# A change to a kernel

A Trainium2 kernel in raw Bass. Each change is traced through the code before it is run; then its result is given, and at the end why.

## The inputs

From the reference program:

~~~python
D_MODEL = 1024
BATCH = 1
SEQ = 1024
DEPTH = 1
CHUNK = 64
Q_BLOCK = 128
D_MIX = D_MODEL
GLA_WIDTH = D_MIX // 2
GLA_HEADS = 4
GLA_DV = GLA_WIDTH // GLA_HEADS
GLA_DK = GLA_DV // 2
GLA_LOWRANK = 16
GLA_TAU = 16.0
DIFF_WIDTH = D_MIX - GLA_WIDTH
DIFF_HEADS = 4
DIFF_DV = DIFF_WIDTH // DIFF_HEADS
DIFF_DQK = DIFF_DV // 2
ROPE_DIM = DIFF_DQK // 4
ROPE_THETA = 500000.0
MEM_LEN = 256
CROSS_HEADS = 4
CROSS_DH = D_MODEL // CROSS_HEADS
EPS = 1e-6
GLA_QK = GLA_HEADS * GLA_DK
DIFF_QK = DIFF_HEADS * 2 * DIFF_DQK
IN_SPLITS = (GLA_QK, GLA_QK, GLA_WIDTH, GLA_WIDTH, GLA_LOWRANK,
             DIFF_QK, DIFF_QK, DIFF_WIDTH, DIFF_WIDTH)
D_IN = 2 * GLA_QK + 2 * GLA_WIDTH + GLA_LOWRANK + 2 * DIFF_QK + 2 * DIFF_WIDTH
kernel_name = "hybrid_gla_diffattn_parallel_heads"
_drawn_inputs = setup_inputs
def setup_inputs(seed: int = 0) -> dict:
    key = jax.random.key(seed)
    ks = jax.random.split(key, 24)
    f32 = jnp.float32
    nrm = lambda k, shape, scale: jax.random.normal(k, shape, f32) * scale
    x = jax.random.normal(ks[0], (BATCH, SEQ, D_MODEL), f32)
    mem = jax.random.normal(ks[1], (BATCH, MEM_LEN, D_MODEL), f32)
    start = jax.random.randint(ks[2], (BATCH, 1), 0, 1024, dtype=jnp.int32)
    positions = (start + jnp.arange(SEQ, dtype=jnp.int32)[None, :]).astype(jnp.int32)
    return {
        "x": x,
        "mem": mem,
        "positions": positions,
        "norm_mix_w": 1.0 + nrm(ks[3], (DEPTH, D_MODEL), 0.02),
        "w_in": nrm(ks[4], (DEPTH, D_MODEL, D_IN), D_MODEL ** -0.5),
        "w_alpha2": nrm(ks[5], (DEPTH, GLA_LOWRANK, GLA_QK), GLA_LOWRANK ** -0.5),
        "b_alpha2": nrm(ks[6], (DEPTH, GLA_QK), 0.1),
        "gla_norm_w": 1.0 + nrm(ks[7], (DEPTH, GLA_DV), 0.02),
        "lam_q1": nrm(ks[8], (DEPTH, DIFF_DQK), 0.1),
        "lam_k1": nrm(ks[9], (DEPTH, DIFF_DQK), 0.1),
        "lam_q2": nrm(ks[10], (DEPTH, DIFF_DQK), 0.1),
        "lam_k2": nrm(ks[11], (DEPTH, DIFF_DQK), 0.1),
        "diff_norm_w": 1.0 + nrm(ks[12], (DEPTH, DIFF_DV), 0.02),
        "w_out": nrm(ks[13], (DEPTH, D_MIX, D_MODEL), D_MIX ** -0.5),
        "norm_cross_w": 1.0 + nrm(ks[14], (DEPTH, D_MODEL), 0.02),
        "norm_mem_w": 1.0 + nrm(ks[15], (DEPTH, D_MODEL), 0.02),
        "w_cq": nrm(ks[16], (DEPTH, D_MODEL, D_MODEL), D_MODEL ** -0.5),
        "w_ckv": nrm(ks[17], (DEPTH, D_MODEL, 2 * D_MODEL), D_MODEL ** -0.5),
        "w_co": nrm(ks[18], (DEPTH, D_MODEL, D_MODEL), D_MODEL ** -0.5),
        "final_norm_w": 1.0 + nrm(ks[19], (D_MODEL,), 0.02),
    }
def setup_inputs(seed=0):
    import zlib
    import numpy as np
    out = dict(_drawn_inputs(seed))
    spreads = {}
    factors = {'norm_mix_w': 3.011,
     'b_alpha2': 3.294,
     'gla_norm_w': 7.163,
     'lam_k1': 8.0,
     'lam_q2': 8.0,
     'diff_norm_w': 8.0,
     'norm_cross_w': 8.0,
     'norm_mem_w': 8.0,
     'final_norm_w': 2.838}
    for name, (base, spread) in spreads.items():
        noise = np.random.default_rng([zlib.crc32(name.encode()), seed]).standard_normal(out[name].shape)
        drawn = base * np.exp(spread * noise) if base else spread * noise
        out[name] = __import__('jax').numpy.asarray(drawn.astype(out[name].dtype))
    for name, factor in factors.items():
        out[name] = (out[name] * factor).astype(out[name].dtype)
    return out
~~~

## The kernel

This version passes the check below. Parts that the changes do not touch are left out, as marked.

~~~python
import math
from contextlib import ExitStack
import numpy as np
from concourse import mybir
F32 = mybir.dt.float32
F32R = mybir.dt.float32r
BF16 = mybir.dt.bfloat16
I32 = mybir.dt.int32
U32 = mybir.dt.uint32
ALU = mybir.AluOpType
ACT = mybir.ActivationFunctionType
AX = mybir.AxisListType
P = 128
S, D, M = 1024, 1024, 256
TT, KT, MT = S // P, D // P, M // P
EPS = 1e-6
CH = 64
GH, GDK, GDV, RANK = 4, 64, 128, 16
DH_N, DQK, DV = 4, 64, 128
XH, XD = 4, 256
ROPE, THETA = 16, 500000.0
LAM_INIT = 0.8 - 0.6 * math.exp(0.0)
NPAIR = GH // 2
NCH = S // CH
GLA_STEPS, DIFF_STEPS = NPAIR * TT, DH_N * TT
NEG = -1e30
C_GQ, C_GK, C_GV, C_GG, C_GA, C_DQ = 0, 256, 512, 1024, 1536, 1552
WC = 512
NW = 13
NRAW = 4
NSTAGE = 4
NV = 11
GROUPS = [("gqk",)] + [("gla", p) for p in range(NPAIR)] + [("diff", h) for h in range(DH_N)]
GROUPS += [("ck", 0), ("ck", 1), ("cv", 0), ("cv", 1)] + [("x", p) for p in range(7)]
GROUPS += [("cq", 0), ("cq", 1), ("cq", 0), ("cq", 1)] + [("y", p) for p in range(7)]
NK = [KT // 2 if kind in ("x", "y") else KT for kind, *_ in GROUPS]
W0 = [sum(NK[:g]) for g in range(len(NK) + 1)]
GROUP_AT = [g for g, n in enumerate(NK) for _ in range(n)]
X_GROUP = GROUPS.index(("x", 0))
X_W0, X_END = W0[X_GROUP], W0[X_GROUP + 7]
Y_GROUP = GROUPS.index(("y", 0))
SUM_SLOT = (X_W0 + 11) % NW
OUT_SUMS = ((0, 2), (2, 3), (0, 2, 3), (0, 1, 2, 3))
PRODUCT_WEIGHTS = {"x": ("b0", "s2", "s1", "s3", "s0", "b3", "b1"), "y": ("b0", "b1", "s2", "s1", "s3", "s0", "b3")}
OUT_ADDENDS = [(which, n) for n in range(4) for which in range(4) if n < len(OUT_SUMS[which])]
def weight_slots():
    in_x = [0, 1, 2, 3, 5, 6, 7, 8, 9, 10]
    behind_x = [9, 10, 0, 1, 2, 3, 11, 12, 4, 5, 6, 7, 8]
    slot, before, holder = [], [], {}
    for n in range(W0[-1]):
        if n < X_W0:
            at0 = n
        elif n < X_END:
            at0 = X_W0 + in_x[(n - X_W0) % len(in_x)]
        else:
            at0 = X_W0 + behind_x[(n - X_END) % NW]
        slot.append(at0 % NW)
        before.append(holder.get(at0 % NW, -1))
        holder[at0 % NW] = n
    return slot, before
SLOT, SLOT_BEFORE = weight_slots()
PROJ_SPLIT = [GLA_STEPS + n for n in (1, 2, 3, 4, TT + 4, 2 * TT + 4, 3 * TT + 4)]
SIDE_BANK = [GLA_STEPS + n for n in (1, 3, TT + 4, 2 * TT + 4, 3 * TT + 4)]
def group_stages():
    use = [[("G0", n, k) for n in range(2) for k in range(KT)]]
    use += [[("proj", p * TT + t) for t in range(TT)] for p in range(NPAIR)]
    use += [[("proj", GLA_STEPS + h * TT + t) for t in range(TT)] for h in range(DH_N)]
    use += [[("K", 4 * g + c) for c in range(4)] for g in range(2)]
    use += [[("V", g, m) for m in range(MT)] for g in range(2)]
    use += [[("X", p, t) for t in range(TT // 2)] for p in range(7)]
    asked = [[[("Q", half, 2 * g + c // 2, c % 2) for c in range(4)] for g in range(2)] for half in range(2)]
    mapped = [[("Y", p, t) for t in range(TT // 2)] for p in range(7)]
    return use + [*asked[0], *asked[1], *mapped]
def stages():
    def tr(t):
        return [("tr", t, 0), ("tr", t, 1)]
    def normed(t):
        return [("sq", t), ("scale", t)]
    def busy(part, n):
        return [("busy", part, n)]
    plan = [("zeros",), *normed(0), *normed(1), ("sq", 2), *busy(0, 24), ("tr", 0, 0), ("pos",), ("scale", 2), ("tr", 0, 1)]
    plan += [*busy(1, 2), ("tr", 1, 0), ("vec",), ("tr", 1, 1), *busy(2, 6), ("sq", 3), ("w", 0), ("tr", 2, 0), ("scale", 3)]
    plan += [("tr", 2, 1), *busy(3, 10), ("G0h", 0), ("w", 1), *tr(3), ("G0h", 1), ("w", 2), ("const",)]
    plan += [*normed(4), ("w", 3), *normed(5), ("const2",), ("ga", 0)]
    plan += [("G0", 0, 0), *normed(6), ("G0", 0, 1), ("z", 0), ("w", 4), *normed(7), ("gate", 0), *tr(4)]
    plan += [("w", 5), ("G0", 0, 2), *tr(5), ("w", 6), ("gsum", 0), ("G0", 0, 3), *tr(6), ("w", 7), ("G0", 0, 4), *tr(7)]
    plan += [("gexp", 0), ("G0", 0, 5), ("gdec", 0), ("w", 8), ("G0", 0, 6), ("w", 9), ("G0", 0, 7), ("w", 10)]
    plan += [("G0e", 0, c) for c in range(4)]
    plan += [("ga", 1), *normed(TT), ("w", 11), ("G0", 1, 0), ("z", 1), ("w", 12), ("ang",), ("gate", 1), ("G0", 1, 1)]
    plan += [*normed(TT + 1), ("G0", 1, 2), *tr(TT), ("w", 13), ("gsum", 1), ("G0", 1, 3), ("w", 14)]
    plan += [("G0", 1, 4), *tr(TT + 1), ("gexp", 1), ("w", 15), ("gdec", 1), ("G0", 1, 5), ("glaprep",), ("qk", 0)]
    plan += [("G0", 1, 6), ("kdT", 0), ("G0", 1, 7), ("sin",)] + [("G0e", 1, c) for c in range(4)]
    plan.extend([("rope",), ("proj", 0), ("gmul", 0)])
    for s in range(GLA_STEPS):
        plan.append(("scp", s))
        if s:
            plan.append(("ovar", s - 1))
        plan.extend([("sc", s), ("kv", s)])
        if s + 1 < GLA_STEPS:
            plan.extend([("qk", s + 1), ("kdT", s + 1)])
        passed = [("ofin", s - 1)] if s else []
        if s + 1 < GLA_STEPS:
            plan.extend([*passed, ("proj", s + 1), ("gmul", s + 1), ("o", s)])
        else:
            plan.extend([*passed, ("proj", s + 1), ("o", s)])
    plan.extend([("ovar", GLA_STEPS - 1), ("proja", GLA_STEPS + 1), ("TQK", 0), ("proj", GLA_STEPS + 1)])
    plan.append(("ofin", GLA_STEPS - 1))
    def turned_maps(i):
        return [("T", i, g) for g in range(i % TT // 4 + 1)]
    def turned_tile(n):
        more = [("loadm", (n + 2) % TT, (n + 2) // TT)] if n + 2 < 2 * TT else []
        return [("MT", n % TT, n // TT), *more]
# ... lines 113 to 194 left out
    def query(u, d):
        return ("Q", u // XH, u % XH, d)
    def split(u, d):
        return ("Qe", u // XH, u % XH, d)
    def head(kind, u):
        return (kind, u // XH, u % XH)
    def turned(u):
        return [(*head("PT", u), m) for m in range(MT)]
    def mixed_values(u):
        return [(*head("O", u), d) for d in range(2)]
    def attend(u):
        plan.extend([query(u + 1, 0), head("SC", u)] + (turned(u - 1) if u % XH else []))
        plan.extend([split(u + 1, 0), head("soft", u), query(u + 1, 1), split(u + 1, 1)])
        plan.extend([("ya", 0, 0), ("ya", 0, 1)] if u == 2 * XH - 2 else [])
        plan.extend(mixed_values(u - 1) if u % XH else [])
# ... lines 210 to 260 left out
    use = group_stages()
# ... lines 262 to 273 left out
        elif stage[0] in ("Q", "K"):
            n = place[(stage[0] + "e", *stage[1:])]
        return plan[n]
    after = {}
    for g in range(2, len(use)):
        before = use[g - 1]
# ... lines 280 to 326 left out
PLAN = with_weights(stages())
SEEN = {}
NTH = {}
for _stage in PLAN:
    SEEN[_stage[0]] = SEEN.get(_stage[0], 0) + 1
    NTH[_stage] = SEEN[_stage[0]]
def at(kind, *which):
    return NTH[(kind, *which)]
def rings(kinds):
    out = {}
    for stage in PLAN:
        if stage[0] in kinds:
            out[stage] = len(out)
    return out
TQK_BANK = [1, 7] + [7 if i % TT < 4 else 1 for i in range(DIFF_STEPS - 2)]
TR = rings({"T", "MT", "HT", "PT"})
TURN_ACT = rings({"T", "HT", "PT"})
SPLIT_X = rings({"xa"})
SUMMED = {stage: n for n, stage in enumerate(
    stage for stage in PLAN if stage[0] == "asum" and stage[1] in ("s3", "s2", "s4"))}
def ring_bank(stage):
    if stage[0] == "T":
        return 6 + stage[2]
    return 7 if stage[0] == "MT" and not stage[2] else 6 + TR[stage] % 2
RELOADS = [stage for stage in PLAN if stage[0] == "MT"]
RELOAD = {stage: n for n, stage in enumerate(RELOADS)}
PJ = rings({"K", "V", "X", "Q", "O", "Y"})
PJ_BANKS = (0, 2, 3, 1)
GROUP_OF = {stage: g for g, use in enumerate(group_stages()) for stage in use}
FIRST_USE = {use[0] for use in group_stages()}
LAST_USE = {use[-1] for use in group_stages()}
SPLIT = rings({"Ke", "V", "Qe"})
MIXED = rings({"O"})
SPLIT_Y = rings({"ya"})
SUMMED_Y = {stage: n for n, stage in enumerate(
    stage for stage in PLAN if stage[0] == "ysum" and stage[1] in ("s3", "s2"))}
def late_banks():
    bank = {stage: PJ_BANKS[n % 4] for stage, n in PJ.items()}
# ... lines 365 to 373 left out
    before, held = {}, {}
# ... lines 375 to 381 left out
LATE_BANK, LATE_BEFORE = late_banks()
def own_signals(kinds):
    count, out = 0, {}
    for stage in PLAN:
        if stage[0] in kinds:
            count += stage not in LAST_USE
            out[stage] = count
    return out
def evictions():
    count, out = 0, {}
    for stage in PJ:
        count += stage[0] not in ("O", "Y") and stage[:2] not in (("X", 0), ("X", 4))
        out[stage] = count
    return out
EVICTED = evictions()
PROJ_DONE = own_signals({"proj"})
LATE_DONE = own_signals({"K", "V", "X", "Q", "O", "Y"})
def new_states(s):
    n = 2 * (s % TT) + 1
    return [n, n + 1] if n + 1 < NCH else [n]
def state_no(s, n):
    return s // TT * (NCH - 1) + n
def wait(eng, sem, value):
    if value > 0:
        eng.wait_ge(sem, value)
def build(nc, a, out):
    with ExitStack() as ctx:
        def sb(name, shape, dt=F32, stack=ctx):
            return stack.enter_context(nc.sbuf_tensor(name, shape, dt))
        def sem(name):
            return ctx.enter_context(nc.semaphore(name))
        bank0 = ctx.enter_context(nc.psum_tensor("bank0", [P, 512], F32))
        bank1 = ctx.enter_context(nc.psum_tensor("bank1", [P, 512], F32))
        wide = ctx.enter_context(nc.psum_tensor("banks2to5", [P, 4, 512], F32))
        last2 = ctx.enter_context(nc.psum_tensor("banks6to7", [P, 2, 512], F32))
        banks = [bank0[:, :], bank1[:, :]] + [wide[:, j, :] for j in range(4)] + [last2[:, j, :] for j in range(2)]
# ... lines 418 to 425 left out
        w_hi = sb("w_hi", [P, NW, WC], F32R)
        w_lo = sb("w_lo", [P, NW, WC], F32R)
        w_raw = sb("w_raw", [P, NRAW, WC])
        ident = sb("ident", [P, P])
# ... lines 430 to 469 left out
        tanh_g = sb("tanh_g", [P, 256], F32, part1)
# ... lines 471 to 475 left out
        k_end = sb("k_end", [P, NPAIR, S], F32, zone_z)
# ... lines 477 to 501 left out
        ke_hi = sb("ke_hi", [P, 2, P], F32R, zone_b)
        ke_lo = sb("ke_lo", [P, 2, P], F32R, zone_b)
        v2 = sb("v2", [P, 2, 2, 256], F32R, zone_b)
# ... lines 505 to 543 left out
        mixed = nc.dram_tensor("mixed", (S, D), F32, kind="Internal").ap()
        out_sums = {"x": nc.dram_tensor("out_sums", (4, KT // 2, P, WC), F32, kind="Internal").ap(),
                    "y": nc.dram_tensor("late_sums", (4, KT // 2, P, WC), F32, kind="Internal").ap()}
# ... lines 547 to 575 left out
        kd_pe, kd_act, kd_dve = sem("kendT_pe"), sem("kendT_hi"), sem("kendT_lo")
        pj_pe, pj_act, pj_dve = sem("proj_pe"), sem("proj_act"), sem("proj_dve")
        v_dve = sem("gla_values_ready")
        sc_pe, sc_cp, sc_act, sc_dve = sem("gla_scores_pe"), sem("gla_masked"), sem("gla_scores_hi"), sem("gla_scores_lo")
# ... lines 580 to 612 left out
        def out_block_rows(kind, block):
            g, k = divmod(block, 2)
            return w_of["w_out" if kind == "x" else "w_co"][4 * k:4 * k + 4, :, WC * g:WC * g + WC]
# ... lines 616 to 639 left out
        def cols(t, n=1):
            return slice(t * P, (t + n) * P)
        def partial(t, n=1):
            rows = (w_hi_rows, w_lo_rows)[t // 2]
            at0 = SUM_SLOT + t % 2
            return rows[:, at0, :] if n == 1 else rows[:, at0:at0 + n, :]
        def out_block(which, t, n=1):
            k, c = {"a11": (0, 4 + t), "a12": (4, 4 + t), "a21": (0, t), "a22": (4, t)}[which]
            return slice(k, k + 4), cols(c, n)
        def raw_block(which, t, n=1):
            rows, c = out_block(which, t, n)
            return mixT[:, rows, c]
        def low_block(which, t):
            rows, c = out_block(which, t)
            return actT_lo[:, rows, c]
        def operand(p, t):
            left = low_block("a21", t), low_block("a22", t)
            right = low_block("a11", t), low_block("a12", t)
            rows, c = out_block("a12", t)
            src = [raw_block("a11", t), mixT_sum[:, rows, c], raw_block("a11", t), raw_block("a22", t),
                   raw_block("a21", t), raw_block("a11", t), raw_block("a12", t)][p]
            if p < 5:
                hi, lo = right if p in (1, 3) else left
            else:
                rows, c = out_block("a11" if p == 5 else "a12", t)
                hi, lo = right[p - 5], actT_hi[:, rows, c]
            return src, hi, lo
        def late_block(which, t, n=1):
            rows, k = {"a11": (mixT, 0), "a12": (mixT, 4), "a21": (mixT_sum, 0), "a22": (mixT_sum, 4)}[which]
            return rows[:, k:k + 4, 4 * P + t * P:4 * P + (t + n) * P]
        def late_operand(p, t):
            src = (late_block("a11", t), late_block("a12", t), late_sum[:, :, cols(t)], late_block("a11", t),
                   late_block("a22", t), late_block("a21", t), late_block("a11", t))[p]
            rows = slice(4 * (p % 2), 4 * (p % 2) + 4)
            return src, actT_hi[:, rows, cols(t)], actT_lo[:, rows, cols(t)]
        def late_evicted(p, t):
            return y_dve, 4 * (p - 1) + t + 1
        def mixed_kept(half, h):
            return kept_act, MIXED[("O", half, h, 1)] + 1
        def sum_ready(eng, stage):
            kind, which, n = stage
            if stage in SUMMED:
                eng.wait_ge(sum_dve, SUMMED[stage] + 1)
            elif kind == "cadd":
                eng.wait_ge(part_dve, 2 * which + n + 1)
            else:
                eng.wait_ge((d_first if which == "s1" else d_right)[n], 16)
        def input_bank(t, kk):
            return banks[2 * (t % 2) + kk]
        def input_dest(t, kk):
            hi, lo, c = (actT_hi, actT_lo, cols(t)) if t < TT else (memT_hi, memT_lo, cols(t - TT))
            return hi[:, 4 * kk:4 * kk + 4, c], lo[:, 4 * kk:4 * kk + 4, c]
# ... lines 692 to 705 left out
        def query_keys(i):
            c = cols(i % TT)
            return qkT_hi[:, :, c], qkT_lo[:, :, c], banks[TQK_BANK[i]][:, 0:256].rearrange("p (j c) -> p j c", j=2)
        def late_job(stage):
            kind, *w = stage
            ps = banks[LATE_BANK[stage]]
            if kind == "K":
                return ck_hi[:, w[0], :], ck_lo[:, w[0], :], ps[:, 0:M], None
            if kind == "V":
                c = slice(WC * w[0], WC * w[0] + WC)
                return cv_hi[:, w[1], c], cv_lo[:, w[1], c], ps, None
            if kind == "Q":
                return cq_hi[:, w[2], :], cq_lo[:, w[2], :], ps, XD ** -0.5
        def proj_bank(s):
            return banks[5] if s in SIDE_BANK else bank0[:, :]
        def matmuls_done(stage):
            if stage in LAST_USE:
                return w_used, W0[GROUP_OF[stage] + 1]
            if stage[0] == "proj":
                return pj_pe, PROJ_DONE[stage]
            return pr_pe, LATE_DONE[stage]
        def row_ready(t):
            if t < TT // 2:
                return xl_dve, t + 1
            return pr_dve, EVICTED[("X", 6, t - TT // 2)]
# ... lines 731 to 733 left out
            def load_input(t):
                src = a["x"][0, cols(t), :] if t < TT else a["mem"][0, cols(t - TT), :]
                sp.dma_start(stage_in[:, t % NSTAGE, :], src).then_inc(d_stage[t % NSTAGE], 16)
            def load_weight(n):
                if n < W0[-1]:
                    src, _ = weight_tile(n)
                    kind, *which = GROUPS[GROUP_AT[n]]
                    made, no = PRODUCT_WEIGHTS[kind][which[0]] if kind in ("x", "y") else ("", 0)
                    if made == "s":
                        sp.wait_ge(d_sum[kind][int(no)], 16 * len(OUT_SUMS[int(no)]))
                    dst = w_raw[:, n % NRAW, :]
                    if len(src.shape) == 3:
                        dst = dst.rearrange("p (j c) -> p j c", j=src.shape[1])
                    sp.dma_start(dst, src).then_inc(d_raw[n % NRAW], 16)
# ... lines 748 to 807 left out
        def _(pool):
            pool.memset(ident[:, :], 0.0).then_inc(pool_c, 1)
            pool.memset(gla_mask[:, :], 1.0).then_inc(pool_c, 1)
            pool.memset(neg_half[:, :], -0.5).then_inc(pool_c, 1)
# ... lines 812 to 818 left out
            def rsqrt(dst, src, n, sem_in, value, sem_out):
                pool.wait_ge(sem_in, value)
                pool.tensor_tensor(dst, src, neg_half[:, 0:n], ALU.pow).then_inc(sem_out, 1)
# ... lines 822 to 911 left out
        def _(act):
            steps = [0]
            def then_wait(ins):
                steps[0] += 1
                ins.then_inc(act_step, 1)
                act.wait_ge(act_step, steps[0])
            squared = []
            def square(src, total, sem_done, value):
                if squared:
                    act.wait_ge(*squared.pop())
                n = src.shape[-1]
                act.activation(junk[:, 0:n], src, ACT.Square, accum_out=total).then_inc(sem_done, 1)
                squared.append((sem_done, value))
            def copy(dst, src, scale=1.0):
                return act.activation(dst, src, ACT.Copy, scale=scale)
            for stage in PLAN:
# ... lines 928 to 936 left out
                elif kind == "tr":
                    hi, _ = input_dest(*w)
                    act.wait_ge(tr_pe, at(*stage))
                    ps = input_bank(*w).rearrange("p (j c) -> p j c", j=4)
                    copy(hi, ps).then_inc(tr_act, 1)
                elif kind == "w":
                    n = w[0]
                    act.wait_ge(d_raw[n % NRAW], 16 * (n // NRAW + 1))
                    wait(act, w_used, SLOT_BEFORE[n] + 1)
                    if n == 0:
                        act.wait_ge(vec_dve, 1)
# ... lines 948 to 951 left out
                    copy(w_hi[:, SLOT[n], :], w_raw[:, n % NRAW, :],
                         1.0 if scale is None else scale).then_inc(w_act, 1)
                elif kind == "gate":
                    n = w[0]
# ... lines 956 to 962 left out
                    then_wait(act.activation(g_l[:, :, :], g_u[:, :, :], ACT.Abs))
                    then_wait(act.activation(g_l[:, :, :], g_l[:, :, :], ACT.Exp, scale=-1.0))
                    act.activation(g_l[:, :, :], g_l[:, :, :], ACT.Ln, bias=1.0).then_inc(ls_act, 1)
                elif kind == "gexp":
                    n = w[0]
                    c = slice(512 * n, 512 * n + 512)
                    act.wait_ge(gG_dve, n + 1)
                    act.activation(q_dec[:, :, c], g_l[:, :, :], ACT.Exp, scale=1.0 / 16).then_inc(ge_act, 1)
                    act.activation(k_inv[:, :, c], g_l[:, :, :], ACT.Exp, scale=-1.0 / 16).then_inc(ge_act, 1)
                    act.wait_ge(gD_dve, n + 1)
                    act.activation(k_end[:, :, c], g_u[:, :, :], ACT.Exp, scale=1.0 / 16).then_inc(ge_act, 1)
                elif kind == "qk":
                    s = w[0]
# ... lines 976 to 980 left out
                    if s >= 2:
                        act.wait_ge(o_pe, at("o", s - 2))
                    copy(q_hi[:, s % 2, 0:4:3, :], q_dec[:, p, cols(t)].rearrange("p (j c) -> p j c", j=2))
                    copy(k_hi[:, s % 2, :], k_inv[:, p, cols(t)]).then_inc(qk_act, 1)
                elif kind == "kdT":
                    s = w[0]
                    act.wait_ge(kd_pe, s + 1)
                    if s >= 2:
                        act.wait_ge(kv_pe, at("kv", s - 2))
                    copy(ke_hi[:, s % 2, :], bank1[:, 0:P]).then_inc(kd_act, 1)
                elif kind == "proj" and w[0] < GLA_STEPS:
                    s = w[0]
                    act.wait_ge(*matmuls_done(stage))
                    if s >= 2:
                        act.wait_ge(o_pe, at("o", s - 2))
                    copy(v2[:, s % 2, 0, :], bank0[:, 0:256])
                    if s:
                        act.wait_ge(pj_dve, s)
                    act.activation(tanh_g[:, :], bank0[:, 256:512], ACT.Tanh, scale=0.5).then_inc(pj_act, 1)
                elif kind == "sc":
                    s = w[0]
                    act.wait_ge(sc_cp, s + 1)
                    if s:
                        act.wait_ge(o_pe, at("o", s - 1))
                    copy(sc_hi[:, :, :], sc_f[:, :, :]).then_inc(sc_act, 1)
                elif kind == "kv":
                    s = w[0]
                    for n in new_states(s):
                        act.wait_ge(st_dve, state_no(s, n))
                        if s >= 2:
                            act.wait_ge(o_pe, at("o", s - 2))
                        copy(st2[:, n % 4, 0, :], state[:, n % 2, :]).then_inc(st_act, 1)
                elif kind == "o":
                    s = w[0]
# ... lines 1015 to 1017 left out
                elif kind == "proj":
# ... lines 1019 to 1021 left out
                    act.wait_ge(*matmuls_done(stage))
                    wait(act, tq_pe, i - 1)
                    copy(qk_tok[:, i % 2, :, ROPE:DQK],
                         ps[:, 0:256].rearrange("p (j c) -> p j c", j=4)[:, :, ROPE:DQK])
                    wait(act, pv_pe, i - NV + TT)
                    copy(dv2[:, i % NV, 0, :], ps[:, 256:384])
                    act.wait_ge(pj_dve, s)
                    act.activation(tanh_g[:, 0:P], ps[:, 384:512], ACT.Tanh, scale=0.5).then_inc(pj_act, 1)
                elif kind == "TQK":
                    i = w[0]
                    act.wait_ge(tq_pe, i + 1)
                    if i == 0:
                        act.wait_ge(qk_dve, GLA_STEPS)
                        act.wait_ge(kd_pe, GLA_STEPS)
                    wait(act, s_pe, i)
                    hi, _, ps = query_keys(i)
                    copy(hi, ps).then_inc(tq_act, 1)
                elif kind == "X" and w[0] == 0:
                    act.wait_ge(*matmuls_done(stage))
                    act.wait_ge(w_used, X_W0)
                    copy(partial(w[1]), banks[LATE_BANK[stage]]).then_inc(pr_copy, 1)
                elif kind == "MT":
                    t, kk = w
                    _, _, ps = ring_job(stage)
                    act.wait_ge(ring_pe, TR[stage] + 1)
                    act.wait_ge(dve_c, 4)
                    act.wait_ge(*matmuls_done(("proj", GLA_STEPS + DIFF_STEPS - TT + t)))
                    copy(mixT[:, 4 * kk:4 * kk + 4, cols(t)], ps,
                         (scale_neg if (t < TT // 2) != kk else scale_out)[:, kk:kk + 1]).then_inc(ring_raw, 1)
                elif kind == "xa":
# ... lines 1052 to 1058 left out
                    src, hi, _ = operand(p, t)
                    copy(hi, src).then_inc(xa_act, 1)
                elif kind in ("T", "HT", "PT"):
                    act.wait_ge(ring_pe, TR[stage] + 1)
# ... lines 1063 to 1077 left out
                    hi, _, ps = ring_job(stage)
                    copy(hi, ps).then_inc(ring_act, 1)
                elif kind == "E":
                    i = w[0]
# ... lines 1082 to 1189 left out
        def _(dve):
            steps = [0]
            def then_wait(ins):
                steps[0] += 1
                ins.then_inc(dve_step, 1)
                dve.wait_ge(dve_step, steps[0])
            def lo_part(dst, src, hi, scale=None):
                if scale is None:
                    return dve.tensor_tensor(dst, src, hi.bitcast(F32), ALU.subtract)
                return dve.scalar_tensor_tensor(dst, src, scale, hi.bitcast(F32), ALU.mult, ALU.subtract)
            for stage in PLAN:
# ... lines 1201 to 1265 left out
                elif kind == "tr":
                    hi, lo = input_dest(*w)
                    dve.wait_ge(tr_act, at(*stage))
                    lo_part(lo, input_bank(*w).rearrange("p (j c) -> p j c", j=4), hi).then_inc(tr_dve, 1)
                elif kind == "w":
                    n = w[0]
                    dve.wait_ge(w_act, n + 1)
                    _, scale = weight_tile(n)
                    lo_part(w_lo[:, SLOT[n], :], w_raw[:, n % NRAW, :], w_hi[:, SLOT[n], :],
                            scale).then_inc(w_dve, 1)
                elif kind == "ga":
                    dve.wait_ge(ga_pe, at(*stage))
                    then_wait(dve.tensor_copy(gaT[:, :], banks[3][0:6 * RANK, :]))
                    low = slice(2 * RANK, 4 * RANK)
                    lo_part(gaT[low, :], banks[3][low, :], gaT[low, :]).then_inc(ga_dve, 1)
                elif kind == "gsum":
                    n = w[0]
# ... lines 1283 to 1290 left out
                    G = g_l[:, :, :].rearrange("p a (j c) -> p (a j) c", c=CH)
# ... lines 1292 to 1299 left out
                elif kind == "G0e":
# ... lines 1301 to 1312 left out
                    else:
                        p = c - NPAIR
                        dve.tensor_tensor(k_inv[:, p, t], ps, k_inv[:, p, t], ALU.mult)
                        dve.tensor_tensor(k_end[:, p, t], ps, k_end[:, p, t], ALU.mult).then_inc(g0_dve, 1)
                elif kind == "glaprep":
                    dve.wait_ge(pool_c, 6)
# ... lines 1319 to 1326 left out
                elif kind == "qk":
                    s = w[0]
                    p, t = divmod(s, TT)
                    dve.wait_ge(qk_act, s + 1)
                    lo_part(q_lo[:, s % 2, 0:4:3, :], q_dec[:, p, cols(t)].rearrange("p (j c) -> p j c", j=2),
                            q_hi[:, s % 2, 0:4:3, :])
                    lo_part(k_lo[:, s % 2, :], k_inv[:, p, cols(t)], k_hi[:, s % 2, :]).then_inc(qk_dve, 1)
                elif kind == "kdT":
                    s = w[0]
                    dve.wait_ge(kd_act, s + 1)
                    lo_part(ke_lo[:, s % 2, :], bank1[:, 0:P], ke_hi[:, s % 2, :]).then_inc(kd_dve, 1)
                elif kind == "proj" and w[0] < GLA_STEPS:
                    s = w[0]
                    dve.wait_ge(pj_act, s + 1)
                    lo_part(v2[:, s % 2, 1, :], bank0[:, 0:256], v2[:, s % 2, 0, :]).then_inc(v_dve, 1)
                elif kind == "gmul":
                    s = w[0]
                    wait(dve, of_dve, s - 1)
                    dve.scalar_tensor_tensor(gate[:, 256 * (s % 2):256 * (s % 2) + 256], tanh_g[:, :], 1.0,
                                             bank0[:, 256:512], ALU.add, ALU.mult).then_inc(pj_dve, 1)
                elif kind == "scp":
                    s = w[0]
                    dve.wait_ge(sc_pe, s + 1)
                    for hh in range(2):
                        last = dve.copy_predicated(sc_f[:, hh, :], gla_mask[:, :].bitcast(U32),
                                                   banks[2 + hh][:, 0:P])
                    last.then_inc(sc_cp, 1)
                elif kind == "sc":
                    s = w[0]
                    dve.wait_ge(sc_act, s + 1)
                    lo_part(sc_lo[:, :, :], sc_f[:, :, :], sc_hi[:, :, :]).then_inc(sc_dve, 1)
                elif kind == "kv":
                    s = w[0]
                    p, t = divmod(s, TT)
                    dve.wait_ge(kv_pe, s + 1)
                    for n in new_states(s):
                        kv = banks[4 + (n - 1) % 2][:, 0:256]
                        no = state_no(s, n)
                        wait(dve, st_dve, no - 1 if n > 1 else 0)
                        if n == 1:
                            dve.tensor_copy(state[:, 1, :], kv).then_inc(st_dve, 1)
# ... lines 1368 to 1371 left out
                    for n in new_states(s):
                        dve.wait_ge(st_act, state_no(s, n))
                        lo_part(st2[:, n % 4, 1, :], state[:, n % 2, :], st2[:, n % 4, 0, :]).then_inc(stl_dve, 1)
                elif kind == "o":
                    s = w[0]
# ... lines 1377 to 1395 left out
                elif kind == "proj":
# ... lines 1397 to 1399 left out
                    if i == 0:
                        dve.wait_ge(dve_c, 3)
                    dve.wait_ge(pj_act, s + 1)
                    whole = proj_bank(s)
                    lo_part(dv2[:, i % NV, 1, :], whole[:, 256:384], dv2[:, i % NV, 0, :])
                    dve.wait_ge(of_dve, GLA_STEPS - (i < 2))
                    wait(dve, pf_dve, i - 3)
                    dve.scalar_tensor_tensor(gate[:, P * (i % 4):P * (i % 4) + P], tanh_g[:, 0:P], 1.0,
                                             whole[:, 384:512], ALU.add, ALU.mult)
# ... lines 1409 to 1411 left out
                    cs, sn = (x[:, t, :].unsqueeze(1).to_broadcast([P, 4, ROPE]) for x in (rope_c, rope_s))
                    wait(dve, tq_pe, i - 1)
                    dve.tensor_tensor(rot_s[:, :, 0:h], ps[:, :, h:ROPE], sn[:, :, 0:h], ALU.mult)
                    dve.tensor_tensor(rot_s[:, :, h:ROPE], ps[:, :, 0:h], sn[:, :, h:ROPE], ALU.mult)
                    then_wait(dve.tensor_tensor(rot_c[:, :, :], ps[:, :, 0:ROPE], cs, ALU.mult))
                    dve.tensor_tensor(rot, rot_c[:, :, :], rot_s[:, :, :], ALU.add).then_inc(pj_dve, 1)
                elif kind == "TQK":
                    hi, lo, ps = query_keys(w[0])
                    dve.wait_ge(tq_act, w[0] + 1)
                    lo_part(lo, ps, hi).then_inc(tq_dve, 1)
                elif kind == "xa":
                    src, hi, lo = operand(*w)
                    dve.wait_ge(xa_act, SPLIT_X[stage] + 1)
                    lo_part(lo, src, hi).then_inc(xa_dve, 1)
                elif kind == "asum" and stage in SUMMED:
                    which, n = w
# ... lines 1428 to 1442 left out
                elif kind in ("T", "HT", "PT"):
                    hi, lo, ps = ring_job(stage)
                    dve.wait_ge(ring_act, TURN_ACT[stage] + 1)
                    lo_part(lo, ps, hi).then_inc(ring_dve, 1)
                elif kind == "max":
                    i = w[0]
# ... lines 1449 to 1646 left out
        def _(pe):
            def mm3(dst, l_hi, l_lo, r_hi, r_lo, start, stop):
                pe.matmul(dst, l_hi, r_hi, start=start, stop=False)
                pe.matmul(dst, l_hi, r_lo, start=False, stop=False)
                return pe.matmul(dst, l_lo, r_hi, start=False, stop=stop)
            def project(stage, dst, stationary, moving, first=0, end=KT):
                g = GROUP_OF[stage]
                for k in range(first, end):
                    n = W0[g] + k
                    if stage in FIRST_USE:
                        pe.wait_ge(w_dve, n + 1)
                    slot = SLOT[n]
                    l_hi, l_lo = stationary(k, slot)
                    r_hi, r_lo = moving(k, slot)
                    last = mm3(dst, l_hi, l_lo, r_hi, r_lo, k == 0, k == KT - 1)
                    if stage in LAST_USE:
                        last.then_inc(w_used, 1)
                return last
            def signal(ins, stage, sem_done):
                if stage not in LAST_USE:
                    ins.then_inc(sem_done, 1)
            def weights(c, n=P):
                return lambda k, slot: (w_hi[:, slot, c:c + n], w_lo[:, slot, c:c + n])
            def activations(c):
                return lambda k, slot: (actT_hi[:, k, c], actT_lo[:, k, c])
            def memory_tokens(c):
                return lambda k, slot: (memT_hi[:, k, c], memT_lo[:, k, c])
# ... lines 1674 to 1689 left out
            def turned_out(n):
                mixed_tiles = sum(stage[0] == "MT" for stage in list(TR)[:n])
                wait(pe, ring_dve, n - mixed_tiles)
                if mixed_tiles > kept[0]:
                    kept[0] = mixed_tiles
                    pe.wait_ge(ring_raw, mixed_tiles)
# ... lines 1696 to 1708 left out
            for stage in PLAN:
# ... lines 1710 to 1714 left out
                elif kind == "vec":
# ... lines 1716 to 1718 left out
                    pe.transpose(banks[5][:, 0:28], vec_rows[:, :], ident[0:28, 0:28])
                    pe.transpose(banks[5][:, 28:36], pos_rows[:, :], ident[0:TT, 0:TT]).then_inc(vec_pe, 1)
                elif kind == "tr":
                    t, kk = w
                    pe.wait_ge(scaled, at("scale", t))
                    wait(pe, tr_dve, at(*stage) - 4)
                    if t % 2 and t > 3:
                        pe.wait_ge(z_act, 1 + (t > TT))
# ... lines 1727 to 1730 left out
                elif kind == "ga":
                    n = w[0]
                    pe.wait_ge(ga_pool, 3)
                    pe.wait_ge(tr_dve, at("tr", 4 * n + 3, 1))
                    wait(pe, z_act, n)
                    c = slice(512 * n, 512 * n + 512)
                    for k in range(KT):
# ... lines 1738 to 1758 left out
                elif kind == "G0":
# ... lines 1760 to 1766 left out
                    for c in range(4):
                        if k == 0:
                            wait(pe, g0_dve, 4 * n + c - 3)
                        last = mm3(banks[4 + c][:, 256 * half:512], w_hi[:, k, cols(c)], w_lo[:, k, cols(c)],
                                   actT_hi[:, k, t], actT_lo[:, k, t], k == 0 and not half, k == KT - 1)
                        if k == KT - 1 and n + c < 4:
                            last.then_inc(g0_pe, 1)
                    if n == 1:
                        last.then_inc(w_used, 1)
                elif kind == "kdT":
                    s = w[0]
                    p, t = divmod(s, TT)
                    if s == 0:
                        pe.wait_ge(g0_dve, 4)
                        pe.wait_ge(tr_dve, at("tr", TT, 1))
                    wait(pe, kd_dve, s)
                    pe.transpose(bank1[:, 0:P], k_end[:, p, cols(t)], ident[:, :]).then_inc(kd_pe, 1)
                elif kind == "proj":
                    s = w[0]
                    if ("proja", s) not in NTH:
                        wait(pe, pj_dve, s)
                    if s == 0:
                        pe.wait_ge(tr_dve, at("tr", TT + 1, 1))
                    last = project(stage, proj_bank(s), activations(cols(s % TT)),
                                   lambda k, slot: (w_hi[:, slot, :], w_lo[:, slot, :]),
                                   KT // 2 if ("proja", s) in NTH else 0)
                    signal(last, stage, pj_pe)
                elif kind == "proja":
                    s = w[0]
                    wait(pe, pj_dve, s - 1 if s in PROJ_SPLIT else s)
                    if s == GLA_STEPS + 1:
                        pe.wait_ge(st_dve, state_no(GLA_STEPS - 1, NCH - 1))
                    project(("proj", s), proj_bank(s), activations(cols(s % TT)),
                            lambda k, slot: (w_hi[:, slot, :], w_lo[:, slot, :]), 0, KT // 2)
                elif kind == "sc":
                    s = w[0]
                    pe.wait_ge(qk_dve, s + 1)
                    wait(pe, sc_cp, s)
                    if s == 0:
                        pe.wait_ge(z_act, 2)
                    j = s % 2
                    parts = ((k_hi, q_hi), (k_hi, q_lo), (k_lo, q_hi))
                    for m, (l, r) in enumerate(parts):
                        for hh in range(2):
                            rows = slice(GDK * hh, GDK * hh + GDK)
                            last = pe.matmul(banks[2 + hh][:, 0:P], l[rows, j, :], r[rows, j, 0:4:3, :],
                                             start=m == 0, stop=m == 2)
                    last.then_inc(sc_pe, 1)
                elif kind == "kv":
                    s = w[0]
                    j = s % 2
                    pe.wait_ge(kd_dve, s + 1)
                    pe.wait_ge(v_dve, s + 1)
                    wait(pe, st_dve, state_no(s - 1, new_states(s - 1)[-1]) if s else 0)
                    if s == 0:
                        pe.wait_ge(g0_dve, 8)
# ... lines 1823 to 1829 left out
                elif kind == "o":
# ... lines 1831 to 1834 left out
                    pe.wait_ge(stl_dve, state_no(s, 2 * t + 1))
                    wait(pe, o_sum, s)
                    if s == 0:
                        pe.wait_ge(g0_dve, 8)
# ... lines 1839 to 1858 left out
                elif kind == "TQK":
                    i = w[0]
                    pe.wait_ge(pj_dve, GLA_STEPS + i + 1)
                    wait(pe, tq_dve, i)
                    if TQK_BANK[i] == 1:
                        wait(pe, pv_sum, i - 2)
                    elif i >= 2:
                        turned_out(TR[("T", i - 2, 0)])
                    if i == 0:
                        pe.wait_ge(kd_dve, GLA_STEPS)
                    if i == 1:
                        pe.wait_ge(o_sum, GLA_STEPS)
# ... lines 1871 to 1874 left out
                elif kind == "S":
# ... lines 1876 to 1878 left out
                    pe.wait_ge(tq_dve, i + 1)
                    wait(pe, s_act, i)
                    if i == 0:
                        pe.wait_ge(dve_c, 1)
# ... lines 1883 to 2004 left out
NAMES = ["x", "mem", "positions", "norm_mix_w", "w_in", "w_alpha2", "b_alpha2", "gla_norm_w", "lam_q1", "lam_k1",
         "lam_q2", "lam_k2", "diff_norm_w", "w_out", "norm_cross_w", "norm_mem_w", "w_cq", "w_ckv", "w_co",
         "final_norm_w"]
def kernel(**inputs):
# ... lines 2009 to 2012 left out
    for name in NAMES:
        array = np.ascontiguousarray(inputs[name])
        arrays[f"in_{name}"] = array
        args[name] = nc.dram_tensor(f"in_{name}", array.shape, mybir.dt.from_np(array.dtype),
                                    kind="ExternalInput").ap()
    out = nc.dram_tensor("out", (1, S, D), F32, kind="ExternalOutput").ap()
# ... lines 2019 to 2022 left out
~~~

## The check

Each version is built for the chip and then run in the instruction-level simulator with its race detector on. The run must end, and the outputs must be finite and agree with the reference within bounds. A version can fail by a data race, a semaphore race, a deadlock, NaN or inf, wrong values, a read of memory that it has not written, or a refusal by the build. The simulator fills memory that was never written with NaN and refuses most reads of bytes that still belong to an earlier tile.

## Change 1, to the kernel above

~~~diff
--- before.py
+++ after.py
@@ -60,6 +60,7 @@
     return slot, before
 SLOT, SLOT_BEFORE = weight_slots()
 PROJ_SPLIT = [GLA_STEPS + n for n in (1, 2, 3, 4, TT + 4, 2 * TT + 4, 3 * TT + 4)]
+OPENED = 3
 SIDE_BANK = [GLA_STEPS + n for n in (1, 3, TT + 4, 2 * TT + 4, 3 * TT + 4)]
 def group_stages():
     use = [[("G0", n, k) for n in range(2) for k in range(KT)]]
@@ -90,17 +91,19 @@
     plan += [*normed(TT + 1), ("G0", 1, 2), *tr(TT), ("w", 13), ("gsum", 1), ("G0", 1, 3), ("w", 14)]
     plan += [("G0", 1, 4), *tr(TT + 1), ("gexp", 1), ("w", 15), ("gdec", 1), ("G0", 1, 5), ("glaprep",), ("qk", 0)]
     plan += [("G0", 1, 6), ("kdT", 0), ("G0", 1, 7), ("sin",)] + [("G0e", 1, c) for c in range(4)]
-    plan.extend([("rope",), ("proj", 0), ("gmul", 0)])
+    plan.extend([("rope",), ("proj", 0), ("gmul", 0), ("proja", 1)])
     for s in range(GLA_STEPS):
         plan.append(("scp", s))
         if s:
             plan.append(("ovar", s - 1))
         plan.extend([("sc", s), ("kv", s)])
         if s + 1 < GLA_STEPS:
-            plan.extend([("qk", s + 1), ("kdT", s + 1)])
+            plan.extend([("qk", s + 1), ("projb", s + 1), ("kdT", s + 1)])
         passed = [("ofin", s - 1)] if s else []
         if s + 1 < GLA_STEPS:
-            plan.extend([*passed, ("proj", s + 1), ("gmul", s + 1), ("o", s)])
+            plan.extend([*passed, ("proj", s + 1), ("gmul", s + 1)])
+            plan.extend([("proja", s + 2)] if s + 2 < GLA_STEPS else [])
+            plan.append(("o", s))
         else:
             plan.extend([*passed, ("proj", s + 1), ("o", s)])
     plan.extend([("ovar", GLA_STEPS - 1), ("proja", GLA_STEPS + 1), ("TQK", 0), ("proj", GLA_STEPS + 1)])
@@ -717,7 +720,11 @@
             if kind == "Q":
                 return cq_hi[:, w[2], :], cq_lo[:, w[2], :], ps, XD ** -0.5
         def proj_bank(s):
+            if s < GLA_STEPS:
+                return banks[s % 2]
             return banks[5] if s in SIDE_BANK else bank0[:, :]
+        def kd_bank(s):
+            return banks[2 if s else 1]
         def matmuls_done(stage):
             if stage in LAST_USE:
                 return w_used, W0[GROUP_OF[stage] + 1]
@@ -987,16 +994,16 @@
                     act.wait_ge(kd_pe, s + 1)
                     if s >= 2:
                         act.wait_ge(kv_pe, at("kv", s - 2))
-                    copy(ke_hi[:, s % 2, :], bank1[:, 0:P]).then_inc(kd_act, 1)
+                    copy(ke_hi[:, s % 2, :], kd_bank(s)[:, 0:P]).then_inc(kd_act, 1)
                 elif kind == "proj" and w[0] < GLA_STEPS:
                     s = w[0]
                     act.wait_ge(*matmuls_done(stage))
                     if s >= 2:
                         act.wait_ge(o_pe, at("o", s - 2))
-                    copy(v2[:, s % 2, 0, :], bank0[:, 0:256])
+                    copy(v2[:, s % 2, 0, :], proj_bank(s)[:, 0:256])
                     if s:
                         act.wait_ge(pj_dve, s)
-                    act.activation(tanh_g[:, :], bank0[:, 256:512], ACT.Tanh, scale=0.5).then_inc(pj_act, 1)
+                    act.activation(tanh_g[:, :], proj_bank(s)[:, 256:512], ACT.Tanh, scale=0.5).then_inc(pj_act, 1)
                 elif kind == "sc":
                     s = w[0]
                     act.wait_ge(sc_cp, s + 1)
@@ -1334,16 +1341,16 @@
                 elif kind == "kdT":
                     s = w[0]
                     dve.wait_ge(kd_act, s + 1)
-                    lo_part(ke_lo[:, s % 2, :], bank1[:, 0:P], ke_hi[:, s % 2, :]).then_inc(kd_dve, 1)
+                    lo_part(ke_lo[:, s % 2, :], kd_bank(s)[:, 0:P], ke_hi[:, s % 2, :]).then_inc(kd_dve, 1)
                 elif kind == "proj" and w[0] < GLA_STEPS:
                     s = w[0]
                     dve.wait_ge(pj_act, s + 1)
-                    lo_part(v2[:, s % 2, 1, :], bank0[:, 0:256], v2[:, s % 2, 0, :]).then_inc(v_dve, 1)
+                    lo_part(v2[:, s % 2, 1, :], proj_bank(s)[:, 0:256], v2[:, s % 2, 0, :]).then_inc(v_dve, 1)
                 elif kind == "gmul":
                     s = w[0]
                     wait(dve, of_dve, s - 1)
                     dve.scalar_tensor_tensor(gate[:, 256 * (s % 2):256 * (s % 2) + 256], tanh_g[:, :], 1.0,
-                                             bank0[:, 256:512], ALU.add, ALU.mult).then_inc(pj_dve, 1)
+                                             proj_bank(s)[:, 256:512], ALU.add, ALU.mult).then_inc(pj_dve, 1)
                 elif kind == "scp":
                     s = w[0]
                     dve.wait_ge(sc_pe, s + 1)
@@ -1780,17 +1787,28 @@
                         pe.wait_ge(g0_dve, 4)
                         pe.wait_ge(tr_dve, at("tr", TT, 1))
                     wait(pe, kd_dve, s)
-                    pe.transpose(bank1[:, 0:P], k_end[:, p, cols(t)], ident[:, :]).then_inc(kd_pe, 1)
+                    wait(pe, sc_cp, s)
+                    pe.transpose(kd_bank(s)[:, 0:P], k_end[:, p, cols(t)], ident[:, :]).then_inc(kd_pe, 1)
                 elif kind == "proj":
                     s = w[0]
                     if ("proja", s) not in NTH:
                         wait(pe, pj_dve, s)
                     if s == 0:
                         pe.wait_ge(tr_dve, at("tr", TT + 1, 1))
+                    first = OPENED if s < GLA_STEPS else KT // 2
                     last = project(stage, proj_bank(s), activations(cols(s % TT)),
                                    lambda k, slot: (w_hi[:, slot, :], w_lo[:, slot, :]),
-                                   KT // 2 if ("proja", s) in NTH else 0)
+                                   first if ("proja", s) in NTH else 0)
                     signal(last, stage, pj_pe)
+                elif kind in ("proja", "projb") and w[0] < GLA_STEPS:
+                    s = w[0]
+                    if s == 1 and kind == "proja":
+                        pe.wait_ge(kd_dve, 1)
+                    if kind == "proja":
+                        wait(pe, pj_dve, s - 1)
+                    project(("proj", s), proj_bank(s), activations(cols(s % TT)),
+                            lambda k, slot: (w_hi[:, slot, :], w_lo[:, slot, :]),
+                            0 if kind == "proja" else 1, 1 if kind == "proja" else OPENED)
                 elif kind == "proja":
                     s = w[0]
                     wait(pe, pj_dve, s - 1 if s in PROJ_SPLIT else s)
@@ -1804,6 +1822,8 @@
                     wait(pe, sc_cp, s)
                     if s == 0:
                         pe.wait_ge(z_act, 2)
+                    else:
+                        pe.wait_ge(kd_dve, s + 1)
                     j = s % 2
                     parts = ((k_hi, q_hi), (k_hi, q_lo), (k_lo, q_hi))
                     for m, (l, r) in enumerate(parts):
~~~

### Trace

1. Hunks in order.
 - `OPENED = 3`: a module constant.
 - Plan: `("proja", 1)` ahead of the loop, `("projb", s + 1)` between `qk` and `kdT`, and `("proja", s + 2)` between `gmul` and `o`.
 - `proj_bank(s)`: bank s % 2 for s < 16. New `kd_bank(s)`: bank 1 for s = 0, otherwise bank 2.
 - ACT `kdT` and `proj`, DVE `kdT`, `proj` and `gmul`: operands renamed to those banks.
 - PE `kdT`: new wait on `sc_cp`, new destination.
 - PE `proj`: starts at k = 3 for GLA steps that have a `proja`.
 - PE: new branch `proja`/`projb`, using `kd_dve`, `pj_dve`, `w_dve` and `w_used`.
 - PE `sc`: waits `kd_dve` s+1 when s > 0.

2. Plan walk, GLA_STEPS = 16.
 - Before the loop: proj 0, gmul 0, proja 1.
 - s = 0: scp 0, sc 0, kv 0, qk 1, projb 1, kdT 1, proj 1, gmul 1, proja 2, o 0.
 - s = 7: scp 7, ovar 6, sc 7, kv 7, qk 8, projb 8, kdT 8, ofin 6, proj 8, gmul 8, proja 9, o 7.
 - s = 14: projb 15, kdT 15, proj 15, gmul 15, and no proja 16, since 16 < 16 is false.
 - s = 15: proj 16 as before.
 Each of steps 1..15 therefore gets one proja, one projb and one proj, in that order. ("proja", 16) stays out of `NTH`.

3. Coverage of k. proja calls `project(..., 0, 1)`, projb `project(..., 1, 3)`, and proj runs from `first` = 3 to 8, giving 0, 1-2, 3-7. Step 0 has no proja and runs 0..7. `start` is `k == 0`, which occurs once, and `stop` is on the last product of k = 7. Diff steps keep `KT // 2`; their proja reaches the old branch because the new one requires `w[0] < GLA_STEPS`.

4. Does anything clear or dirty the open group? The Trainium skill's PSUM page says that a start clears the bits over the output's whole bank in the written quadrants. proja 2 opens bank 0 after proj 1, which is in bank 1. Before projb 2 the PE writes sc 1 in banks 2 and 3 and kv 1 in banks 4 and 5, plus o 0. The bank used by `o` is on left-out lines, but its first trip waits `g0_dve` 8, the release of the G0 banks 4..7. kdT 2 goes to bank 2. No printed write enters bank 0. For odd steps bank 1 would be hit by kdT, but `banks[2 if s else 1]` moves kdT 1 onward away.

5. Bank 1 at its first trip. kdT 0 writes bank 1, ACT reads it, and DVE reads it behind `kd_act` 1 and raises `kd_dve` to 1. proja 1 has `pe.wait_ge(kd_dve, 1)`, which covers both readers. Earlier input transposes in bank 1 (t = 8, kk = 1) were waited for by kdT 0 through `tr_dve` at tr(TT, 1).

6. Reuse of banks 0 and 1. gmul s raises `pj_dve` to s+1. proja 2 writes bank 0 and waits `pj_dve` 1, so gmul 0 has finished. gmul 0 follows the v lo read on DVE, which waited `pj_act` 1, raised after ACT's copy and tanh. proja 9 waits 8 (gmul 7, bank 1). proja 15 waits 14 (gmul 13, bank 1). proj s has no wait of its own, but proja s precedes it on the PE and nothing takes the bank between. proj 16 in bank 0 waits `pj_dve` 16.

7. Could ACT or DVE read a bank before its sum is whole? `signal` stays only in the `proj` branch, so `pj_pe` rises after k = 7. For steps 7 and 15 `matmuls_done` uses `w_used` W0[g+1]: 16 for step 7. G0 1 gave 8, proja 7 gives the 9th, projb 7 the 10th and 11th, proj 7 the 12th to 16th. ACT's wait for 16 is met only at the end.

8. kdT now shares bank 2, columns 0..127, with the scores. For s = 1: sc 0 writes, scp 0 copies and raises `sc_cp` to 1 behind both hh copies, and kdT 1 waits `sc_cp` 1. ACT reads, then DVE reads and `kd_dve` becomes 2. sc 1 waits `kd_dve` 2. At s = 8 the values are `sc_cp` 8 and `kd_dve` 9; at s = 15 they are 15 and 16. Both hand-overs are closed, also against the skill's rule that two engines may not touch one bank and quadrant at once. A stale bit left by the transpose does not matter, because sc begins with `start=m == 0` in each bank.

9. Do those waits form a cycle?
 - DVE order, weight tiles aside: scp 0, sc 0, kv 0, qk 1, kdT 1, proj 1, gmul 1, o 0, scp 1.
 - PE order: sc 0, kv 0, projb 1, kdT 1, proj 1, proja 2, o 0, sc 1.
 - kdT 1 needs DVE's scp 0, which needs only sc 0.
 - sc 1 needs DVE's kdT 1, which needs ACT's kdT 1 and PE's kdT 1; all lie earlier in the plan.
 - proja 2 before o 0 needs gmul 0, which needs no o. proja 9 before o 7 needs gmul 7, which needs `of_dve` 6, raised by finished outputs that depend on o 5 and earlier.
 - ACT's proj 2 needs o 0, already issued by the PE before projb 2.
 No cycle appears there.

10. Weight slots. Group 1 is n = 8..15 in slots 8..12, 0, 1, 2. Group 2 is n = 16..23 in slots 3..10. proja 8 passes stage ("proj", 8), which is in `FIRST_USE`, so it waits `w_dve` 17; projb 8 waits 18 and 19; proj 8 waits 20..24. Are those casts able to run? w 16 needs `w_used` 4, w 17 5 and w 18 6, all from G0 1. w 21, 22 and 23 need 9, 10 and 11, from proja 7 and projb 7, earlier than before. Releasing slot 8 after proja 7 is sound, as no later step reads n = 8.

11. Would w 16 be placed ahead of proja 8 in the plan? Placement is in `with_weights` and `behind`, partly left out. The printed part ties group g to `before = use[g - 1]`, here proj 0..7. w 16 is the first of eight tiles, its slot is free from G0 1 on, and proja 8 comes after proj 7 and gmul 7. Only a placement behind a stage later than gmul 7 would deadlock; no printed line gives that. This remains the open point.

12. Boundary into the diff part. TQK 0 writes bank 1, lately proj 15's bank. It waits `pj_dve` 17, past gmul 15. proja 17 uses bank 5 and waits `pj_dve` 16 and `st_dve`. `kd_dve` 16 is still waited for. Bank 2's last GLA contents are the scores of sc 15, as before, since that wait puts kdT 15's readers before them.

13. Operands and buffers. `banks[...]` slices are [P, 512] F32, so `[:, 0:P]`, `[:, 0:256]` and `[:, 256:512]` are in bounds. v2, ke_hi and gate keep their slots s % 2, tanh_g stays a single buffer, and v2, tanh_g, ke_hi and gate keep their waits (`o_pe` s-2, `pj_dve` s, `kv_pe` s-2, `of_dve` s-1). proja s+2 reads only w_hi, w_lo and actT, whose columns were completed before proj 0 for t < 8. ACT's tanh for s waits `pj_dve` s, so gmul s-1 has read tanh_g.

14. Weighing. The riskiest new access is the kdT transpose into score bank 2, closed by `wait(pe, sc_cp, s)` before it and `pe.wait_ge(kd_dve, s + 1)` in sc. The other is proja opening a bank two steps ahead, closed by `wait(pe, pj_dve, s - 1)`. What remains is the unseen position of w 16 and any unseen user of bank 0 or 1. The forecast is a pass.

Verdict before the run: it passes the check (chance of passing: 87 in 100).

### Result

The version passed the check. It also gave the right result on a Trainium2 chip.

## Why change 1 passed

A near version failed with a data race:

~~~text
PsumBankConflict: PSUM bank conflict (core 0): PE WRITE(banks2to5) and the earlier Activation READ(banks2to5) both use PSUM bank 2, partitions 0-31, and nothing orders them: the earlier instruction is Activation instruction #75 and engine PE is only synchronized with Activation instructions through #74.
Prior Instruction I-990 : ACT Activation wait:S[kendT_pe]>=2 out=[dt.float32r@ke_hi_set+128:[[256, 128], [1, 128]]] in=[dt.float32@banks2to5_set:[[2048, 128], [1, 128]], 0, 1, 0] func=ActivationFunctionType.Copy  update:S[kendT_hi]++1
[cut]
~~~

From that version to this one:

~~~diff
--- before.py
+++ after.py
@@ -1823,4 +1823,6 @@
                     if s == 0:
                         pe.wait_ge(z_act, 2)
+                    else:
+                        pe.wait_ge(kd_dve, s + 1)
                     j = s % 2
                     parts = ((k_hi, q_hi), (k_hi, q_lo), (k_lo, q_hi))
~~~

The easiest place to break is bank 2. `kd_bank(s)` now puts the k_end transpose of every step after 0 into columns 0..127 of the bank that takes the scores of head 0. Both hand-overs need an order. `wait(pe, sc_cp, s)` holds the transpose until DVE has copied the previous scores. In `sc`, `pe.wait_ge(kd_dve, s + 1)` holds the score matmuls until DVE's `ke_lo` is done. DVE waits for `kd_act` first, so that wait covers ACT's read too.

The near version lacked only the second wait. ACT's read of bank 2 into `ke_hi`, behind `kendT_pe` >= 2, is `kdT` 1, and PE was ordered only through the ACT instruction before it. The PE write is likely the first matmul of `sc` 1, since its remaining waits, `qk_dve` 2 and `sc_cp` 1, say nothing of that copy. The deciding rule is in the message and on the PSUM page: two engines may not use one bank and quadrant unordered. Before the change the transpose had bank 1, apart from the scores, and its next write waited `kd_dve`.

The groups opened early are safe as well: from s = 2 on, `proja` s waits `pj_dve` s-1, after the last reader of its bank; `proja` 1 waits `kd_dve` 1, after the readers of `kdT` 0 in bank 1.

The trace in hindsight. The forecast was right. Step 8 decided it: it traced both directions of the bank 2 hand-over, with `sc_cp` 1 and `kd_dve` 2 at s = 1, and named the very wait that the near version lacks. Steps 4 to 7 close the early-opened groups. Steps 10 and 11 recount correctly (slots 3..10, `w_dve` 17, 18, 19, then 20..24), but the place of w 16 rested on left-out `with_weights`. Step 4 rested on left-out lines for the bank of `o`. The pass settles both doubts for the simulator, and the correct chip result agrees.

To carry over. When a PSUM bank gains a second kind of tenant, check a wait in each direction: the new writer on the old tenant's last reader, and the old writer on the new tenant's last reader, on every engine that reads it.
